# Transformer block with two gated FFNs around a two-branch attention mixer

A Trainium2 kernel in Tile, and a series of changes to it. Each change is traced through the code, then its result is given.

The kernel runs a gated FFN, a mixer and a second gated FFN on a 1024 by 1024 activation. Matrix operands are split into a rounded F32R part and a remainder, and `mm3` adds three products of them per block in PSUM; the FFNs form block sums and differences so that seven block products do the work of eight. In the mixer, units 0 to 3 compute stick-breaking attention (`sb_weights`, `sb_out`) and units 4 to 7 differential attention (`da_weights`, `da_out`), each step's output being carried into the next step, after that step's score matmuls. The outputs, normalised in `da_out`, are stored to the DRAM tile `y_d`, which is loaded back half by half for the merge. Tile derives the semaphores from the order of the code, and the pools' tags and `bufs` bound how many tiles of each kind are alive.

## The inputs

The reference program's inputs, by name, type and shape:

~~~text
x: float32 [1, 1024, 1024]
c: float32 [1, 1024]
w_ada: float32 [1, 1024, 9216]
b_ada: float32 [1, 9216]
norm_pre: float32 [1, 3, 1024]
norm_post: float32 [1, 3, 1024]
ffn1_w_gate: float32 [1, 1024, 2816]
ffn1_w_up: float32 [1, 1024, 2816]
ffn1_w_down: float32 [1, 2816, 1024]
w_in: float32 [1, 1024, 5120]
da_lambda_q1: float32 [1, 64]
da_lambda_k1: float32 [1, 64]
da_lambda_q2: float32 [1, 64]
da_lambda_k2: float32 [1, 64]
da_subln: float32 [1, 128]
w_branch_sb: float32 [1, 512, 1024]
w_branch_da: float32 [1, 512, 1024]
w_out: float32 [1, 1024, 1024]
ffn2_w_gate: float32 [1, 1024, 2816]
ffn2_w_up: float32 [1, 1024, 2816]
ffn2_w_down: float32 [1, 2816, 1024]
~~~

## The kernel

This version passes the check below. Parts that the changes do not touch are left out, as marked.

~~~python
import math
from contextlib import ExitStack
import numpy as np
import concourse.bacc as bacc
import concourse.bass as bass
import concourse.tile as tile
from concourse import mybir
from concourse.bass_utils import run_bass_kernel_spmd
from concourse.masks import make_identity
F32 = mybir.dt.float32
F32R = mybir.dt.float32r
BF16 = mybir.dt.bfloat16
AF = mybir.ActivationFunctionType
ALU = mybir.AluOpType
PSUM = bass.MemoryType.PSUM
DRAM = bass.MemoryType.DRAM
P = 128
D = 1024
S = 1024
NK = D // P
NT = S // P
HALF = 512
DFF = 2816
NFF = DFF // P
EPS = 1e-6
NEG = -1e30
DA_HEADS = 4
HD = 64
LAMBDA_INIT = 0.8 - 0.6 * math.exp(-0.3 * 0)
NPAIR = NFF // 2
ROWS = 4
QT = 13
NFIRST = 3
STEPS = ((6, 8, 10), (0, 3, 6, 9), (1, 3, 5, 7), (2, 6, 9), (2, 5, 8), (4, 6, 8))
STG = 6
SB = 6
EXP_LN_TABLE = 6
SCALE = 1.0 / math.sqrt(HD)
def build(ctx, tc, A, out):
    nc = tc.nc
    V, ACT, PE, POOL, SP = nc.vector, nc.scalar, nc.tensor, nc.gpsimd, nc.sync
    const = ctx.enter_context(tc.tile_pool(name="const", bufs=1))
    dram = ctx.enter_context(tc.tile_pool(name="dram", bufs=1, space=DRAM))
    upool = ctx.enter_context(tc.tile_pool(name="upool", bufs=1))
    wpool = ctx.enter_context(tc.tile_pool(name="wpool", bufs=1))
    extra = {}
    mpool = ctx.enter_context(tc.tile_pool(name="mpool", bufs=1))
    ident = const.tile([P, P], F32, name="ident")
    make_identity(nc, ident)
    ones = const.tile([P, P], F32, name="ones")
    V.memset(ones, 1.0)
    colsT = const.tile([P, 128], F32, name="colsT")
    badaT, npreT, npostT = colsT[:, :72], colsT[:, 72:96], colsT[:, 96:120]
    few = const.tile([P, 24], F32, name="few")
    eps, lnb, warm = (few[:, n:n + 1] for n in range(3))
    V.memset(eps, EPS)
    V.memset(lnb, -32.0 * math.log(2.0))
    h_dram = [dram.tile([NT, P, D], F32, name=f"h_dram{i}") for i in range(2)]
    def bank_bufs(tag):
        return {"bufs": 6} if tag == "pa" else {}
    c_dram = dram.tile([1, D], F32, name="c_dram")
    def mod_sum(w, c, col, add, scale=1.0):
        return V.tensor_tensor_reduce(out=w, in0=w, in1=c, scale=scale, scalar=add, op0=ALU.mult, op1=ALU.add, accum_out=col)
    def mod_col(mp, j, c, add, scale=None):
        t = const.tile([P, NK], F32, name=f"modcol{j}")
        for k in range(NK):
            w = mp.tile([P, D], F32, name="wada", tag="row", bufs=ROWS - 1)
            SP.dma_start(w, A["wada"][j * NK + k])
            mod_sum(w, c, t[:, k:k + 1], add[:, k:k + 1], 1.0 if scale is None else scale[:, k:k + 1])
            yield
        return t
    def pre_cols(i):
        return badaT[:, (3 * i + 1) * NK:(3 * i + 2) * NK], npreT[:, i * NK:(i + 1) * NK]
    def post_cols(i):
        return badaT[:, (3 * i + 2) * NK:(3 * i + 3) * NK], npostT[:, i * NK:(i + 1) * NK]
    def prepare_pre(i):
        add, scale = pre_cols(i)
        return V.scalar_tensor_tensor(add, add, 1.0, scale, ALU.add, ALU.mult)
    def prepare_cols():
        for i in range(3):
            if i > 0:
                prepare_pre(i)
            add, scale = post_cols(i)
            V.tensor_scalar_mul(scale, scale, 1.0 if i == 1 else 0.5)
            V.tensor_mul(add, add, scale)
    def silu_c(mp):
        c = mp.tile([P, D], F32, name="csil", tag="csil")
        SP.dma_start(c, c_dram.broadcast_to([P, D]))
        return c
    def mods(mp, i, c):
        b = yield from mod_col(mp, 3 * i, c, badaT[:, 3 * i * NK:(3 * i + 1) * NK])
        a = yield from mod_col(mp, 3 * i + 1, c, *pre_cols(i))
        ab[i] = a, b
    def mod_gate(mp, i, c):
        g = yield from mod_col(mp, 3 * i + 2, c, *post_cols(i))
        row = dram.tile([1, D], F32, name=f"g_dram{i}")
        SP.dma_start(row.rearrange("o (k p) -> p (o k)", p=P), g)
        gates[i] = row.broadcast_to([P, D])
    ab, gates = {}, {}
    after = []
    started = []
    made = []
    def split(src, pool=None, tag="ws", bufs=4, eng=V):
        raw = wpool.tile([P, D], F32, name="raw", tag="raw", bufs=2)
        SP.dma_start(raw, src)
        h = (pool or wpool).tile([P, D], F32R, name="wsH", tag=tag + "H", bufs=bufs)
        l = (pool or wpool).tile([P, D], F32R, name="wsL", tag=tag + "L", bufs=bufs)
        made[:] = ACT.copy(h, raw).ins, eng.tensor_sub(l, raw, h.bitcast(F32)).ins
        return h, l
    def rstd_of(src, parts=1):
        junk = mpool.tile([P, D + 64], BF16, name="junk", tag="junk", bufs=1)
        ss = mpool.tile([P, 2], F32, name="ss", tag="ss", bufs=4)
        w = D // parts
        for n in range(parts):
            ACT.activation(junk[:, n * w:(n + 1) * w], src[:, n * w:(n + 1) * w], AF.Square, scale=1.0 / 32.0, accum_out=ss[:, n:n + 1])
        if parts == 2:
            V.tensor_add(ss[:, 0:1], ss[:, 0:1], ss[:, 1:2])
        sq = mpool.tile([P, 1], F32, name="sq", tag="sq", bufs=4)
        ACT.activation(sq, ss[:, 0:1], AF.Sqrt, bias=eps)
        r = mpool.tile([P, 1], F32, name="rs", tag="rs", bufs=4)
        V.reciprocal(r, sq)
        return r
    def u_tile(c, k, half):
        pool = upool if half == 0 else extra["u1"]
        return pool.tile([P, HALF], F32R, name=f"u{c}{k}_{half}", tag=f"u{c}{k}_{half}")
    U, kept = {}, {}
    def pre_norm(src, eng=V):
        r = rstd_of(src)
        if eng is ACT:
            ACT.mul(src, src, r)
        else:
            eng.tensor_scalar_mul(src, src, r)
    def modulate(mp, ps, k, half, ab, mtag="u32", bufs=3, eng=V):
        a, b = ab
        u32 = mp.tile([P, HALF], F32, name="u32", tag=mtag, bufs=bufs)
        ACT.activation(u32, ps, AF.Identity, bias=b[:, k:k + 1], scale=a[:, k:k + 1])
        H, L = u_tile("H", k, half), u_tile("L", k, half)
# ... lines 138 to 140 left out
    def transposed(psum, hn, k, half, tag):
        ps = psum.tile([P, HALF], F32, name="tps", tag=tag, **bank_bufs(tag))
        for q in range(4):
            PE.transpose(ps[:, q * P:(q + 1) * P], hn[4 * half + q][:, k * P:(k + 1) * P], ident)
        return ps
    def transpose_half(mp, psum, hn, half, ab, ks=range(NK), tag="gu", **kw):
        for k in ks:
            modulate(mp, transposed(psum, hn, k, half, tag), k, half, ab, **kw)
            yield
    def mm3(ps, pairs):
        n = len(pairs)
        for i, ((aH, aL), (bH, bL)) in enumerate(pairs):
            PE.matmul(ps, aH, bH, start=i == 0, stop=False)
            PE.matmul(ps, aH, bL, start=False, stop=False)
            PE.matmul(ps, aL, bH, start=False, stop=i == n - 1)
    def wproj(ps, w, half):
        H, L = w
        mm3(ps, [((H[:, k * P:(k + 1) * P], L[:, k * P:(k + 1) * P]), U[k, half]) for k in range(NK)])
    def rstds(pool, srcs):
        n = len(srcs)
        ss = pool.tile([P, 4], F32, name="ss4", tag="ss4", bufs=2)
        for j, src in enumerate(srcs):
            junk = mpool.tile([P, D + 64], BF16, name="junk", tag="junk", bufs=1)
            ACT.activation(junk[:, :D], src, AF.Square, scale=1.0 / 32.0, accum_out=ss[:, j:j + 1])
            yield
        sq = pool.tile([P, 4], F32, name="sq4", tag="sq4", bufs=2)
        ACT.activation(sq[:, :n], ss[:, :n], AF.Sqrt, bias=eps)
        r = pool.tile([P, 4], F32, name="rs4", tag="rs4", bufs=2)
        V.reciprocal(r[:, :n], sq[:, :n])
        return r
    def post_norm_tile(y, g, res, dst, parts=1, tail=False):
        r = rstd_of(y, parts)
        cuts = [slice(0, HALF), slice(HALF, D)] if tail else [slice(0, D)]
        for c in cuts:
            V.scalar_tensor_tensor(y[:, c], y[:, c], r, g[:, c], ALU.mult, ALU.mult)
        for c in cuts:
            V.tensor_add(y[:, c], y[:, c], res[:, c])
            SP.dma_start(dst[:, c], y[:, c])
    def halves(pool, src, tag, bufs, w=HALF, eng=V):
        h = pool.tile([P, w], F32R, name=tag + "H", tag=tag + "H", bufs=bufs)
        l = pool.tile([P, w], F32R, name=tag + "L", tag=tag + "L", bufs=bufs)
        n = src.shape[1]
        h, l = h[:, :n], l[:, :n]
        ACT.copy(h, src)
        eng.tensor_sub(l, src, h.bitcast(F32))
        return h, l
    def take_first(hn, q):
        return V.tensor_sub(hn[q][:, :HALF], hn[4 + q][:, :HALF], hn[q][:, :HALF])
    def half1_blocks(pools, fp, psum, hn, abi, tag, taken=None):
        a, b = abi
        def operands(pool, names):
            for n in names:
                TB[n] = [[pool.tile([P, HALF], F32R, name=f"{n}{hl}", tag=f"{n}{hl}", bufs=4) for _ in range(4)] for hl in "HL"]
        operands(pools[0], ("T2", "B22", "T1"))
        if taken is not hn:
            for q in range(4):
                take_first(hn, q)
        def tile(n):
            return fp.tile([P, HALF], F32, name=n, tag="q", bufs=QT)
        def put(n, j, t):
            h, l = TB[n]
            h, l = h[j], l[j]
            ACT.copy(h, t)
            V.tensor_sub(l, t, h.bitcast(F32))
        def block(n, k, half, scale, bias, tag):
            t = tile(n)
            ACT.activation(t, transposed(psum, hn, k, half, tag), AF.Identity, bias=bias, scale=scale)
            return t
        b22, t2, early = [], [], set()
        for j in range(4):
            t1 = block("t1", j, 0, a[:, j:j + 1], 0.0, "pa")
            b22.append(block("b22", j + 4, 1, a[:, j + 4:j + 5], b[:, j + 4:j + 5], tag))
            t2.append(tile("t2"))
            V.tensor_sub(t2[j], b22[j], t1)
            put("T2", j, t2[j])
            put("T1", j, t1)
            if j in kept:
                V.tensor_sub(t2[j], kept.pop(j), t2[j])
                early.add(j)
            yield
        yield
# ... lines 222 to 236 left out
    TB = {}
    def first_half(n, j):
        return U[j, 0] if n == "B11" else U[j + 4, 0]
    def product(ps, w, bs, first, blocks=range(4)):
        H, L = w
# ... lines 242 to 247 left out
    class Matrix:
        def __init__(self, fp, psum, src, gate):
            self.fp, self.psum, self.src, self.gate = fp, psum, src, gate
            self.c, self.w, self.parts = {}, None, None
        def load(self, raw=None, **kw):
            wH, wL = self.raw_halves(self.src[:, 0:2], raw, **kw)
            self.w = {"A11": (wH[:, :HALF], wL[:, :HALF]), "A12": (wH[:, HALF:], wL[:, HALF:])}
        def raw_halves(self, src, raw, **kw):
            if raw is None:
                raw = wpool.tile([P, 2, HALF], F32, name="raw", tag="raw", bufs=2)
                SP.dma_start(raw, src)
            self.r1 = raw
            return halves(wpool, raw.rearrange("p a b -> p (a b)"), "ws", 4, D, **kw)
        def sums(self, late, again, tag="s"):
            r1 = self.r1
            if again:
                pool, t = (wpool, "raw") if tag == "s" else (late, "r0")
                r1 = pool.tile([P, 2, HALF], F32, name="raw", tag=t, bufs=2)
                SP.dma_start(r1, self.src[:, 0:2])
            r2 = self.r2 = self.fp.tile([P, 2, HALF], F32, name="raw2", tag="raw2", bufs=2)
            SP.dma_start(r2, self.src[:, 2:4])
            s21 = late.tile([P, 2, HALF], F32, name="s21", tag=tag, bufs=4)
            self.s34 = s34 = late.tile([P, 2, HALF], F32, name="s34", tag=tag, bufs=4)
            V.tensor_add(s21[:, 1], r2[:, 0], r2[:, 1])
            V.tensor_sub(s21[:, 0], s21[:, 1], r1[:, 0])
            H = wpool.tile([P, D], F32R, name="wsH", tag="wsH", bufs=4)
            L = wpool.tile([P, D], F32R, name="wsL", tag="wsL", bufs=4)
# ... lines 275 to 283 left out
        def sums34(self):
            H, L = halves(wpool, self.s34.rearrange("p a b -> p (a b)"), "ws", 4, D)
            self.w["S3"], self.w["S4"] = (H[:, :HALF], L[:, :HALF]), (H[:, HALF:], L[:, HALF:])
        def last(self):
            self.w["A22"] = halves(wpool, self.r2[:, 1], "ws", 4, D)
        def q(self):
            return self.fp.tile([P, HALF], F32, name="q", tag="q", bufs=QT)
# ... lines 291 to 298 left out
        def start_parts(self):
            self.bank = self.psum.tile([P, HALF], F32, name="bank", tag="pa", bufs=6)
# ... lines 301 to 306 left out
            b = self.psum.tile([P, HALF], F32, name="bank2", tag=tag, bufs=bufs)
# ... lines 308 to 315 left out
        def copy11(self):
            self.c11 = self.q()
            return ACT.copy(self.c11, self.bank)
# ... lines 319 to 326 left out
        def start(self):
            self.part(8)
        def p6(self):
            product(self.bank, self.w["S2"], block_of("T2"), False)
            self.c12 = self.q()
            ACT.copy(self.c12, self.bank)
        def p5(self):
            self.b = self.psum.tile([P, HALF], F32, name="bank2", tag="pb", bufs=1)
            product(self.b, self.w["S1"], block_of("T1"), True)
            self.c22 = self.q()
            self.copied = ACT.copy(self.c22, self.b)
        def p7(self):
            product(self.bank, self.w["S3"], block_of("T3"), False)
            self.added = V.tensor_add(self.c22, self.bank, self.c22)
            self.out("C22", self.c22)
        def p3(self):
            product(self.b, self.w["S4"], block_of("B22"), False)
            V.tensor_add(self.c12, self.b, self.c12)
            self.out("C12", self.c12)
        def p4(self):
            product(self.bank, self.w["A22"], block_of("T4"), False)
            self.out("C21", self.bank)
    def block_of(n):
        H, L = TB[n]
        return lambda k: (H[k], L[k])
    def rest(late, m, between=None):
# ... lines 353 to 361 left out
        m.p4()
    def rest_first(late, ms, done):
        for i, m in enumerate(ms[:2]):
            if i:
# ... lines 366 to 391 left out
    def hidden(late, c, hs, hd):
        a11, a12, a21, a22 = hs["C11"], hs["C21"], hs["C12"], hs["C22"]
        s21 = late.tile([P, 2, HALF], F32, name="s21", tag="s", bufs=4)
        s34 = late.tile([P, 2, HALF], F32, name="s34", tag="s", bufs=4)
# ... lines 396 to 399 left out
        for n, t in (("A11", a11), ("A12", a12), ("A22", a22)):
            hd[n, c] = dram.tile([P, HALF], F32, name=f"hd_{n}_{c}_{len(hd)}")
# ... lines 402 to 404 left out
    def store_queue(c):
        return POOL if c == NPAIR - 1 else SP
    def both(hd, n0, n1, c, t):
        d = dram.tile([P, 2, HALF], F32, name=f"d_{n0}_{c}")
        hd[n0, c], hd[n1, c] = d[:, 0], d[:, 1]
        store_queue(c).dma_start(d, t)
    def down_sums(fp, late, src, c, hd):
        r1 = wpool.tile([P, 2, HALF], F32, name="raw", tag="raw", bufs=2)
        SP.dma_start(r1, src[:, 0:2])
        r2 = fp.tile([P, 2, HALF], F32, name="raw2", tag="raw2", bufs=2)
        SP.dma_start(r2, src[:, 2:4])
        t21 = late.tile([P, 2, HALF], F32, name="t21", tag="s", bufs=4)
        t34 = late.tile([P, 2, HALF], F32, name="t34", tag="s", bufs=4)
# ... lines 418 to 423 left out
    def ffn(wg, wu, wd, start, pending, steps_fn, per_pair, steps2_fn, i, res_src, dst):
        hd = {}
        with tc.tile_pool(name="ffa", bufs=1, side="left", reuse_waits="tile") as fp, \
                tc.tile_pool(name="ffa_ps", bufs=1, space=PSUM, reuse_waits="tile") as psum:
            mats = {}
            def pair(c):
                g = Matrix(fp, psum, A[wg][c], None)
                mats[c] = g, Matrix(fp, psum, A[wu][c], g)
                return mats[c]
            first = [m for c in range(NFIRST) for m in pair(c)]
            start(fp, psum, first)
            with tc.tile_pool(name="fft", bufs=1, side="left", reuse_waits="tile") as tp, ExitStack() as more:
# ... lines 436 to 441 left out
                with tc.tile_pool(name="ffs", bufs=1, side="left", reuse_waits="tile") as sp:
# ... lines 443 to 446 left out
                pools.append(more.enter_context(tc.tile_pool(name="fft2", bufs=1, side="left", reuse_waits="tile")))
# ... lines 448 to 454 left out
                with tc.tile_pool(name="late", bufs=1, side="right", reuse_waits="tile") as late:
# ... lines 456 to 470 left out
                            def between(m=m, c=c):
                                with tc.issue_after(m.summed.ins):
                                    hidden(late, c - 1, mats[c - 1][1].c, hd)
                                    if c == NFIRST + 1:
                                        down_sums(fp, late, A[wd][NFIRST - 1], NFIRST - 1, hd)
# ... lines 476 to 482 left out
        with tc.tile_pool(name="ffb0", bufs=1, side="left", reuse_waits="tile") as np_, \
                tc.tile_pool(name="ffb", bufs=1, side="left", reuse_waits="tile") as fp, \
                tc.tile_pool(name="nrm", bufs=1, side="left", reuse_waits="tile") as nrm, \
                tc.tile_pool(name="ffb_ps", bufs=4, space=PSUM, reuse_waits="tile") as psum:
            grow = np_.tile([P, D], F32, name="grow", tag="grow")
# ... lines 488 to 492 left out
            B = {"B11": 0, "B21": 2, "B22": 3}
            loads = []
            after[:] = [loads]
            def raw(n, c, cols=slice(0, HALF)):
                t = fp.tile([P, HALF], F32, name="stg", tag="stg", bufs=STG)[:, cols]
                loads.append(SP.dma_start(t, (A[wd][c][:, B[n]] if n in B else hd[n, c])[:, cols]))
                return t
            def mm(ps, s, t, ts, first, last, check, part=(0, 1, 2)):
                (sH, sL), (tH, tL) = s, t
                for n, (a, b) in enumerate(((sH, tH), (sH, tL), (sL, tH))):
                    if n in part:
                        PE.matmul(ps, a[:, ts], b, start=first and n == 0, stop=last and n == 2, skip_group_check=not check)
# ... lines 505 to 508 left out
            def finish(t):
                res = np_.tile([P, D], F32, name="res", tag="res", bufs=res_bufs)
# ... lines 511 to 515 left out
            def finish_all(ts):
                res, late = {}, []
                def load_res(t):
                    res[t] = np_.tile([P, D], F32, name="res", tag="res", bufs=res_bufs)
                    SP.dma_start(res[t], res_src(t))
                def moved():
                    with tc.issue_after(loads[-1].ins):
                        while late:
                            late.pop(0)()
# ... lines 525 to 546 left out
            for p, (sn, tn, bk) in enumerate((("A11", "B11", "A"), ("A12", "B21", "B"), ("S2", "T2", "A"), ("S1", "T1", "B"),
                                              ("S4", "B22", "B"), ("S3", "T3", "A"), ("A22", "T4", "A"))):
                if p in (0, 1, 3):
                    banks[bk] = [psum.tile([P, HALF], F32, name="bank" + bk, tag="p" + bk) for _ in range(4)]
# ... lines 551 to 555 left out
                if p < 6:
                    for c in range(NPAIR):
# ... lines 558 to 565 left out
                        if p == 5:
                            next(due, None)
                        def block(c, s, t, ms=range(4), **kw):
                            for m in ms:
                                mm(bank[m], s, t, slice(m * P, (m + 1) * P), fresh and c == 0, c == NPAIR - 1, fresh, **kw)
# ... lines 571 to 644 left out
    def open_y():
        ypool[:] = [yp.enter_context(tc.tile_pool(name="ypool", bufs=1, side="right", reuse_waits="tile"))]
    def y_tile(t):
        return ypool[0].tile([P, D], F32, name=f"y{t}", tag=f"y{t}")
    open_y()
    xt = []
    def load_x(t):
        xt.append(y_tile(t))
        SP.dma_start(xt[t], A["x"][t * P:(t + 1) * P, :])
    def start0(fp, psum, mats):
        with tc.tile_pool(name="ff0", bufs=1, side="left", reuse_waits="tile") as sp:
            start0_(sp, fp, psum, mats)
    def start0_(sp, fp, psum, mats):
        ccol = sp.tile([P, NK], F32, name="ccol", tag="ccol")
# ... lines 659 to 666 left out
        def queue(engine, f, *args, **kw):
            with tc.issue_after(queued[engine]) if engine in queued else ExitStack():
                i = f(*args, **kw)
            queued[engine] = i.ins
            return i
        def on_v(f, *args, **kw):
            return queue("V", f, *args, **kw)
        def on_a(f, *args, **kw):
            return queue("A", f, *args, **kw)
        c = sp.tile([P, D], F32, name="csil", tag="csil")
        spread = []
        for h in range(2):
            ps = psum.tile([P, HALF], F32, name="cps", tag="pa", bufs=6)
# ... lines 680 to 682 left out
        acol = const.tile([P, NK], F32, name="acol0")
        bcol = const.tile([P, NK], F32, name="bcol0")
        ab[0] = acol, bcol
        rows, raws = {}, {}
        def load_row(j):
            rows[j] = sp.tile([P, D], F32, name="w0", tag="row", bufs=10)
            SP.dma_start(rows[j], A["wada"][j])
        def load_raw(i):
            raws[i] = sp.tile([P, 2, HALF], F32, name="raw0", tag="raw0", bufs=4)
            SP.dma_start(raws[i], mats[i].src[:, 0:2])
# ... lines 693 to 699 left out
        def shift(k):
            return on_v(mod_sum, rows[k], c, bcol[:, k:k + 1], badaT[:, k:k + 1])
        def scale(k):
            add, mul = pre_cols(0)
            return on_v(mod_sum, rows[NK + k], c, acol[:, k:k + 1], add[:, k:k + 1], mul[:, k:k + 1])
        ss = sp.tile([P, NT], F32, name="ss8", tag="ss8")
        sq = sp.tile([P, NT], F32, name="sq8", tag="sq8")
        rs = sp.tile([P, NT], F32, name="rs8", tag="rs8")
        def square(t):
            junk = mpool.tile([P, D + 64], BF16, name="junk", tag="junk", bufs=1)
            on_a(ACT.activation, junk[:, :D], xt[t], AF.Square, scale=1.0 / 32.0, accum_out=ss[:, t:t + 1])
        def root(t0, t1):
            on_a(ACT.activation, sq[:, t0:t1], ss[:, t0:t1], AF.Sqrt, bias=eps)
        def inverse(t0, t1):
            on_v(V.reciprocal, rs[:, t0:t1], sq[:, t0:t1])
        def normed(t, engine):
            if engine is ACT:
                on_a(ACT.mul, xt[t], xt[t], rs[:, t:t + 1])
            else:
                on_v(V.tensor_scalar_mul, xt[t], xt[t], rs[:, t:t + 1])
        def weights(m, raw):
            H, L = (wpool.tile([P, D], F32R, name="ws" + n, tag="ws" + n, bufs=4) for n in "HL")
# ... lines 722 to 746 left out
        for k in range(NK):
            pool, tag, bufs = (sp, "u32", 3) if k < 4 else (fp, "q", QT)
            u32 = pool.tile([P, HALF], F32, name="u32", tag=tag, bufs=bufs)
# ... lines 750 to 752 left out
            H, L = u_tile("H", k, 0), u_tile("L", k, 0)
# ... lines 754 to 803 left out
    def start_half(fp, psum, mats):
        pass
    def pending0(pools, fp, psum, tag):
        return half1_blocks(pools, fp, psum, xt, ab[0], tag, xt)
# ... lines 808 to 814 left out
    def steps1b(mp):
        yield from mods(mp, 2, silu_c(mp))
    def steps2(mp):
        yield from mod_gate(mp, 2, silu_c(mp))
    def no_steps(mp):
        yield
# ... lines 821 to 825 left out
def mixer(e):
# ... lines 827 to 831 left out
    V, ACT, PE, POOL, SP = nc.vector, nc.scalar, nc.tensor, nc.gpsimd, nc.sync
    split, mm3, wproj, ident = n.split, n.mm3, n.wproj, n.ident
    g_d = dram.tile([2, NK, P, S], F32, name="g_d")
    y_d = dram.tile([2, 2, 2, P, 2, HALF], F32, name="y_d")
    stack0, stack = ExitStack(), ExitStack()
    n.extra["u1"] = stack0.enter_context(tc.tile_pool(name="u1", bufs=1, side="left", reuse_waits="tile"))
    with tc.tile_pool(name="mixa", bufs=1, side="left", reuse_waits="tile") as pa, \
            tc.tile_pool(name="mix_ps", bufs=2, space=PSUM, reuse_waits="tile") as psum, stack:
        lo, hi = slice(0, HD), slice(HD, P)
        class Job:
            def __init__(self, srcs):
                self.srcs = srcs
                self.order = (0, 1)
                self.w = None
                self.it = None
            def load(self):
                if self.w is None:
                    self.w = [split(s) for s in self.srcs]
            def step(self):
                if self.it is None:
                    self.load()
                    self.it = self.run()
                return next(self.it, self) is not self
# ... lines 855 to 864 left out
            def columns(self, half):
                ps = psum.tile([P, HALF], F32, name="pps", tag="gu")
                H, L = self.w[0]
                yield from self.product(ps, [((H[:, k * P:(k + 1) * P], L[:, k * P:(k + 1) * P]), U[k, half]) for k in range(NK)])
                return ps
            def run(self):
                for half in self.order:
                    yield from self.half(half)
                    yield
        class QJob(Job):
            def __init__(self, block, scale):
                super().__init__([A["win"][block]])
                self.scale = scale
            def half(self, half):
                if half == 0:
                    self.out = pa.tile([P, 2, S], F32R, name="q", tag="q", bufs=2)
# ... lines 881 to 886 left out
        class KJob(Job):
            def __init__(self, block):
                super().__init__([A["win"][block]])
            def half(self, half):
                if half == 0:
                    self.out = (pa.tile([P, 2, S], F32R, name="kd", tag="kd", bufs=2),
                                pa.tile([P, 2, S], F32R, name="kl", tag="kl", bufs=2))
# ... lines 894 to 901 left out
        class GateJob(Job):
            def __init__(self, gi, c):
                super().__init__([A["win"][24 + gi * 8 + c]])
                self.dst = g_d[gi, c]
            def half(self, half):
                ps = yield from self.columns(half)
                gt = pa.tile([P, HALF], F32, name="gt", tag="gt", bufs=2)
                ACT.copy(gt, ps)
                SP.dma_start(self.dst[:, half * HALF:(half + 1) * HALF], gt)
        class VJob(Job):
            def __init__(self, branch, c):
                super().__init__([A["wv"][branch, c, kh] for kh in range(2)])
                self.sb = branch == 0
            def half(self, half):
                if half == 0:
                    self.out = pa.tile([P, NT, 4, 2, HD] if self.sb else [P, NT, 2, 256], F32R, name="v", tag="v")
                v = self.out
                for t in range(4 * half, 4 * half + 4):
                    ts = slice((t % 4) * P, (t % 4 + 1) * P)
                    ps = psum.tile([P, HALF], F32, name="vps", tag="z", bufs=3)[:, :256]
# ... lines 922 to 929 left out
                    H, L = (v[:, t, :, 0], v[:, t, :, 1]) if self.sb else (v[:, t, 0], v[:, t, 1])
# ... lines 931 to 939 left out
        def advance(n):
            if n > 0 and keep[0]:
                with tc.issue_after(last_pe[0].ins):
                    advance_(n)
            else:
                advance_(n)
# ... lines 946 to 954 left out
        def qk(q, k, i, qb, c0, c1):
            z = psum.tile([P, HALF], F32, name="z", tag="z", bufs=3)[:, :c1 - c0]
# ... lines 957 to 961 left out
        def pieces(qb):
            L = (qb + 1) * P
            return L, [(c0, min(c0 + HALF, L)) for c0 in range(0, L, HALF)]
        hook = [None]
        def av(w0, w1, j, fill):
            def transpose(g):
                ps = psum.tile([P, 2, 256], F32, name="trp", tag="tr", bufs=2)
                for i in range(2):
                    kb = 2 * g + i
                    ks = slice(kb * P, (kb + 1) * P)
                    if kb <= 2 * j:
                        PE.transpose(ps[:, i, :P], w0[:, ks], ident)
                    last_pe[0] = PE.transpose(ps[:, i, P:] if kb <= 2 * j else ps[:, i, :P], w1[:, ks], ident)
                tH = mp.tile([P, 2, 256], F32R, name="tH", tag="tH", bufs=3)
                tL = mp.tile([P, 2, 256], F32R, name="tL", tag="tL", bufs=3)
                ps, h, l = (t.rearrange("p a b -> p (a b)")[:, :HALF if g < j else 3 * P] for t in (ps, tH, tL))
                ACT.copy(h, ps)
                V.tensor_sub(l, ps, h.bitcast(F32))
                return tH, tL
            def group(low, g, t):
                for i in range(2):
                    kb = 2 * g + i
                    last = kb == 2 * j + 1
                    qs = slice(P, 256) if last else slice(0, 256)
                    mms(low, kb, t[:, i, :P] if last else t[:, i], qs, kb == 0 and not low, last and low == 1)
            def hooked():
                if hook[0] is not None:
                    hook[0]()
                    hook[0] = None
# ... lines 991 to 1006 left out
        def run_av(it, mms):
            try:
                it.send(mms)
            except StopIteration:
                pass
        def y_dst(branch, k, rows, j):
            return y_d[branch, j // 2, k // 2, rows, k % 2, (j % 2) * 256:(j % 2 + 1) * 256]
        def sb_weights(hp, par, j, q, k, fill):
            ws = []
            for qb in (2 * j, 2 * j + 1):
                L, cuts = pieces(qb)
                be = mp.tile([P, S], F32, name="be", tag="wa", bufs=4)
                f = mp.tile([P, S], F32, name="f", tag="wb", bufs=2)
                for c0, c1 in cuts:
                    z = qk(q, k, par, qb, c0, c1)
                    if c1 == L:
                        PE.matmul(z[:, c1 - P - c0:], identb, mask_sb, start=False, stop=True, skip_group_check=True)
                    ACT.activation(be[:, c0:c1], z, AF.Sigmoid)
                    last_act[0] = ACT.activation(f[:, c0:c1], z, AF.Sigmoid, scale=-1.0)
                    fill(1)
                yield
                fr = f[:, :L][:, ::-1]
                V.tensor_tensor_scan(fr, fr, fr, 1.0, ALU.mult, ALU.bypass)
                V.tensor_mul(be[:, :L - 1], be[:, :L - 1], f[:, 1:L])
                ws.append(be)
            yield ws
        def sb_out(hp, par, j, it, vt, fill):
            h = 2 * hp + par
            pav = psum.tile([P, HALF], F32, name="pav", tag="av", bufs=1)
            def mms(low, kb, w, qs, first, last):
                PE.matmul(pav[:, qs], vt[:, kb, h % 4].rearrange("p a d -> p (a d)"), w, start=first, stop=last)
            run_av(it, mms)
            y = mp.tile([P, 256], F32, name="ysb", tag="y32", bufs=2)
            ACT.copy(y[:HD], pav[hi, :256])
            V.tensor_add(y[:HD], pav[lo, :256], y[:HD])
            SP.dma_start(y_dst(0, hp, (lo, hi)[par], j), y[:HD])
        def da_weights(h, j, q, k, fill):
            slope = 2.0 ** (-8.0 * (h + 1) / DA_HEADS)
            ws = []
            for qb in (2 * j, 2 * j + 1):
                L, cuts = pieces(qb)
                es, rs = [], []
                for m in range(2):
                    ex = mp.tile([P, S], F32, name="ex", tag="wa" if m == 0 else "wb", bufs=4 if m == 0 else 2)
                    mx = mp.tile([P, 2], F32, name="mx", tag="mx", bufs=4)
                    for i, (c0, c1) in enumerate(cuts):
                        z = qk(q, k, m, qb, c0, c1)
                        V.tensor_tensor_reduce(out=ex[:, c0:c1], in0=z, in1=dist[:, S - L + c0:S - L + c1], op0=ALU.subtract,
                                               op1=ALU.max, scale=1.0, scalar=NEG, accum_out=mx[:, i:i + 1])
                        fill(1)
                    nm = mp.tile([P, 1], F32, name="nm", tag="nm", bufs=4)
# ... lines 1058 to 1060 left out
                    sm = mp.tile([P, 1], F32, name="sm", tag="sm", bufs=4)
                    ACT.activation(ex[:, :L], ex[:, :L], AF.Exp, bias=nm, scale=slope, accum_out=sm)
                    r = mp.tile([P, 1], F32, name="r", tag="r", bufs=4)
                    V.reciprocal(r, sm)
                    es.append(ex)
                    rs.append(r)
                r2 = mp.tile([P, 1], F32, name="r2", tag="r2", bufs=4)
                V.tensor_mul(r2, rs[1], lam)
                V.tensor_scalar_mul(es[1][:, :L], es[1][:, :L], r2)
                V.scalar_tensor_tensor(es[0][:, :L], es[0][:, :L], rs[0], es[1][:, :L], ALU.mult, ALU.subtract)
                ws.append(es[0])
            return ws
        def da_out(h, j, it, vt, fill):
            pav = psum.tile([P, HALF], F32, name="pav", tag="av", bufs=1)
            o = pav[:, :256]
            def mms(low, kb, w, qs, first, last):
                cs = slice((h % 2) * P, (h % 2 + 1) * P)
                last_pe[0] = PE.matmul(o[:, qs], vt[:, kb, 0, cs], w, start=first, stop=last)
                if not low:
                    PE.matmul(o[:, qs], vt[:, kb, 1, cs], w, start=False, stop=False)
            run_av(it, mms)
            ms = mp.tile([P, 280], F32, name="ms", tag="ms", bufs=1)[:, :256]
            y = mp.tile([P, 256], F32, name="yda", tag="y32", bufs=2)
            ACT.activation(ms, o, AF.Square)
            ACT.copy(y, o)
            fill(1)
            pn = psum.tile([P, HALF], F32, name="pn", tag="z", bufs=3)[:, :256]
            PE.matmul(pn, n.ones, ms, start=True, stop=True)
            V.tensor_scalar(ms, pn, 1.0 / P, EPS, ALU.mult, ALU.add)
            ln = mp.tile([P, 256], F32, name="ln", tag="ln", bufs=1)
            ACT.activation(ln, ms, AF.Ln, scale=2.0 ** -64)
            ACT.activation(ln, ln, AF.Exp, scale=-0.5, bias=n.lnb)
            V.tensor_mul(ms, ms, ln)
            V.tensor_mul(ms, ms, ln)
            V.tensor_scalar(ms, ms, -0.5, 1.5, ALU.mult, ALU.add)
            V.scalar_tensor_tensor(ln, ln, subs, ms, ALU.mult, ALU.mult)
            V.tensor_mul(y, y, ln)
            SP.dma_start(y_dst(1, h, slice(0, P), j), y)
        def qk_jobs(u):
            if u < 4:
                return QJob(u, SCALE), KJob(4 + u)
            h = u - 4
            slope = 2.0 ** (-8.0 * (h + 1) / DA_HEADS)
            return QJob(12 + h, SCALE / slope), KJob(16 + h)
        cur = qk_jobs(0)
        vjob = VJob(0, 0)
        first = [cur[0], cur[1], vjob]
        with tc.issue_after(n.after[0][10 * NPAIR].ins):
            for job in first:
                job.load()
        half1 = n.pending(pa, psum, tag="tr", mtag="gt", bufs=2)
        for half in range(2):
            for job in first:
                for i, _ in enumerate(job.half(half)):
                    if half == 0 and job is vjob and i >= 32 and i % 8 == 0:
                        next(half1, None)
            if half == 0:
                list(half1)
        n.yp.close()
        mp = stack.enter_context(tc.tile_pool(name="mixb", bufs=1, side="right", reuse_waits="tile"))
        identb = mp.tile([P, P], BF16, name="identb")
        V.tensor_copy(identb, ident)
        mask_sb = mp.tile([P, P], BF16, name="mask_sb")
        SP.dma_start(mask_sb, A["mask_sb"])
        dist = mp.tile([P, S], F32, name="dist")
        SP.dma_start(dist, A["dist"])
        subT = mp.tile([P, 16], F32, name="subT")[:, :1]
        SP.dma_start(subT, A["subT"])
        subs = mp.tile([P, 1], F32, name="subs")
        V.tensor_scalar_mul(subs, subT, 1.0 - LAMBDA_INIT)
        lam = mp.tile([P, 1], F32, name="lam")
        e2 = []
        for i in range(2):
            lq = mp.tile([P, HD], F32, name=f"lq{i}", tag="lq", bufs=2)
            SP.dma_start(lq, A[f"lq{i + 1}"].broadcast_to([P, HD]))
            lk = mp.tile([P, HD], F32, name=f"lk{i}", tag="lk", bufs=2)
            SP.dma_start(lk, A[f"lk{i + 1}"].broadcast_to([P, HD]))
            V.tensor_mul(lq, lq, lk)
            d = mp.tile([P, 1], F32, name=f"ld{i}")
            V.reduce_sum(d, lq, axis=mybir.AxisListType.X)
            ex = mp.tile([P, 1], F32, name=f"le{i}")
            ACT.activation(ex, d, AF.Exp)
            e2.append(ex)
        V.tensor_sub(lam, e2[0], e2[1])
        V.tensor_scalar_add(lam, lam, LAMBDA_INIT)
# ... lines 1146 to 1151 left out
        for u in range(8):
            sb = u < 4
            if u == 4:
                with tc.issue_after(last_act[0].ins):
                    load = ACT.add_instruction(mybir.InstLoadActFuncSet(
                        name=nc.get_next_instruction_name(), engine=ACT.engine, act_func_set_id=EXP_LN_TABLE))
                order.enter_context(tc.issue_after(load.ins if hasattr(load, "ins") else load))
            unit_jobs = []
            nxt = None
# ... lines 1161 to 1163 left out
            for _ in range(n_gates[u]):
                unit_jobs.append(gates.pop(0))
            jobs.extend(unit_jobs)
            total = 48 * len(jobs) - (24 if u == 7 else 0)
            steps = [(par, j) for par in range(2) for j in range(NT // 2)] if sb else [(0, j) for j in range(NT // 2)]
            wt = [.5, .5, .5, 1, 3] if u == 7 else [1] * (len(steps) + 1)
            points = sum(wt[si + 1] * (2 * (j + 1) + (not sb)) + wt[si] * sum(len(pieces(qb)[1]) for qb in (2 * j, 2 * j + 1)) * (1 if sb else 2)
                         for si, (_, j) in enumerate(steps))
            done[0] = 0
            seen = [0]
            def fill(n):
                seen[0] += n * wt[si]
                advance(max(0, min(total, int(total * seen[0] / points)) - done[0]))
            q, k = cur[0].out, cur[1].out
            if u == 7:
                y0 = [pa.tile([P, 2, 2, HALF], F32, name="y0", tag=t, bufs=2) for t in ("q", "kd")]
# ... lines 1180 to 1182 left out
            for si, (par, j) in enumerate(steps):
                if sb:
                    blocks = sb_weights(u, par, j, q, k, fill)
                    next(blocks)
                if carry is not None:
                    next(carry[0])
                if sb:
                    next(blocks)
                    done_ws = []
                    hook[0] = lambda: done_ws.append(next(blocks))
                else:
                    ws = da_weights(u - 4, j, q, k, fill)
                if carry is not None:
                    carry[1]()
                if sb:
                    if hook[0] is not None:
                        hook[0]()
                        hook[0] = None
# ... lines 1201 to 1210 left out
            if u == 7:
                si = len(steps)
                next(carry[0])
                carry[1]()
            if nxt is not None:
# ... lines 1216 to 1223 left out
        def y_halves(src, br, kp):
            row = []
            for i in range(2):
                H, L = n.u_tile("H", br * 4 + kp * 2 + i, 1), n.u_tile("L", br * 4 + kp * 2 + i, 1)
                ACT.copy(H, src[:, i])
                V.tensor_sub(L, src[:, i], H.bitcast(F32))
                row.append((H, L))
            return row
        ys0 = [[x for kp in range(2) for x in y_halves(y0[br][:, kp], br, kp)] for br in range(2)]
    n.open_y()
    with stack0, tc.tile_pool(name="mrg", bufs=1, side="left", reuse_waits="tile") as mp, \
            tc.tile_pool(name="mrg_ps", bufs=4, space=PSUM, reuse_waits="tile") as psum:
        hn = []
        grow = mp.tile([P, D], F32, name="grow1", tag="grow")
        SP.dma_start(grow, n.gates[1])
        for half in range(2):
            sl = slice(half * HALF, (half + 1) * HALF)
            ys = [] if half else ys0
            behind = ExitStack()
            if half:
                for ins in turn:
                    behind.enter_context(tc.issue_after(ins))
            with behind:
                for br in range(2 * half):
                    row = []
                    for kp in range(2):
                        raw = mp.tile([P, 2, HALF], F32, name="yraw", tag="yraw", bufs=2)
                        SP.dma_start(raw, y_d[br, half, kp])
                        row += y_halves(raw, br, kp)
                    ys.append(row)
            mT = []
            for c2 in range(NK // 2):
                wb = [split(A[w][c2]) for w in ("wbs", "wbd")]
                for ci in range(2):
                    c = 2 * c2 + ci
                    parts = []
                    for br in range(2):
                        wH, wL = wb[br]
                        gt = mp.tile([P, HALF], F32, name="gt2", tag="gt2", bufs=4)
# ... lines 1263 to 1265 left out
                        ps = psum.tile([P, HALF], F32, name="bps", tag="gu")
# ... lines 1267 to 1271 left out
                    mH = mp.tile([P, HALF], F32R, name="mH", tag=f"mH{c}")
                    mL = mp.tile([P, HALF], F32R, name="mL", tag=f"mL{c}")
# ... lines 1274 to 1277 left out
            for q in range(2):
# ... lines 1279 to 1284 left out
                for t in range(4):
                    ts = slice(t * P, (t + 1) * P)
                    ps = psum.tile([P, HALF], F32, name="ops", tag="y")
# ... lines 1288 to 1291 left out
                    if q == 1:
                        tt = 4 * half + t
                        res = mp.tile([P, D], F32, name="res2", tag="res2", bufs=2)
# ... lines 1295 to 1309 left out
    def cols(w, n):
        k, m = w.shape
        return f(w.reshape(k // P, P, m // n, n).transpose(2, 1, 0, 3).reshape(m // n, P, (k // P) * n))
# ... lines 1313 to 1335 left out
def kernel(**inputs):
# ... lines 1337 to 1339 left out
    A = {}
    for name, a in arrays.items():
        A[name] = nc.dram_tensor("in_" + name, a.shape, mybir.dt.from_np(a.dtype), kind="ExternalInput").ap()
    o = nc.dram_tensor("out_0", (S, D), F32, kind="ExternalOutput").ap()
# ... lines 1344 to 1349 left out
~~~

## The check

Each version is built for the chip and then run in the instruction-level simulator with its race detector on. The run must end, and the outputs must be finite and agree with the reference within bounds. A version can fail by a data race (a PSUM bank conflict among them), a semaphore race, a deadlock, NaN or inf, wrong values, a read of memory that it has not written, or a refusal by the build. The simulator fills memory that was never written with NaN and refuses most reads of bytes that still belong to an earlier tile. Tile gives a tile its slot at its first write; tiles of one tag take their slots in the order in which the code first writes them, while other ready work may be reordered; a deadlock over slots is found when the kernel is built.

## Change 1, to the kernel above

~~~diff
--- before.py
+++ after.py
@@ -47,8 +47,8 @@
     mpool = ctx.enter_context(tc.tile_pool(name="mpool", bufs=1))
     ident = const.tile([P, P], F32, name="ident")
     make_identity(nc, ident)
-    ones = const.tile([P, P], F32, name="ones")
-    V.memset(ones, 1.0)
+    ones = const.tile([P, P], F32R, name="ones")
+    V.memset(ones.bitcast(F32), 1.0)
     colsT = const.tile([P, 128], F32, name="colsT")
     badaT, npreT, npostT = colsT[:, :72], colsT[:, 72:96], colsT[:, 96:120]
     few = const.tile([P, 24], F32, name="few")
@@ -1044,6 +1044,8 @@
             slope = 2.0 ** (-8.0 * (h + 1) / DA_HEADS)
             ws = []
             for qb in (2 * j, 2 * j + 1):
+                if qb % 2:
+                    next_norm()
                 L, cuts = pieces(qb)
                 es, rs = [], []
                 for m in range(2):
@@ -1079,23 +1081,35 @@
                 if not low:
                     PE.matmul(o[:, qs], vt[:, kb, 1, cs], w, start=False, stop=False)
             run_av(it, mms)
-            ms = mp.tile([P, 280], F32, name="ms", tag="ms", bufs=1)[:, :256]
             y = mp.tile([P, 256], F32, name="yda", tag="y32", bufs=2)
-            ACT.activation(ms, o, AF.Square)
+            sq = mp.tile([P, 256], F32, name="sq", tag="ln", bufs=1)
+            msH = mp.tile([P, 256], F32R, name="msH", tag="msH", bufs=1)
+            msL = mp.tile([P, 280], F32R, name="msL", tag="ms", bufs=1)[:, :256]
+            ACT.activation(sq, o, AF.Square)
+            ACT.copy(msH, sq)
             ACT.copy(y, o)
+            V.tensor_sub(msL, sq, msH.bitcast(F32))
             fill(1)
-            pn = psum.tile([P, HALF], F32, name="pn", tag="z", bufs=3)[:, :256]
-            PE.matmul(pn, n.ones, ms, start=True, stop=True)
-            V.tensor_scalar(ms, pn, 1.0 / P, EPS, ALU.mult, ALU.add)
-            ln = mp.tile([P, 256], F32, name="ln", tag="ln", bufs=1)
-            ACT.activation(ln, ms, AF.Ln, scale=2.0 ** -64)
-            ACT.activation(ln, ln, AF.Exp, scale=-0.5, bias=n.lnb)
-            V.tensor_mul(ms, ms, ln)
-            V.tensor_mul(ms, ms, ln)
-            V.tensor_scalar(ms, ms, -0.5, 1.5, ALU.mult, ALU.add)
-            V.scalar_tensor_tensor(ln, ln, subs, ms, ALU.mult, ALU.mult)
-            V.tensor_mul(y, y, ln)
-            SP.dma_start(y_dst(1, h, slice(0, P), j), y)
+            def norm():
+                pn = psum.tile([P, HALF], F32, name="pn", tag="z", bufs=3)[:, :256]
+                PE.matmul(pn, n.ones, msH, start=True, stop=False)
+                PE.matmul(pn, n.ones, msL, start=False, stop=True)
+                ms = mp.tile([P, 280], F32, name="ms", tag="ms", bufs=1)[:, :256]
+                V.tensor_scalar(ms, pn, 1.0 / P, EPS, ALU.mult, ALU.add)
+                ln = mp.tile([P, 256], F32, name="ln", tag="ln", bufs=1)
+                ACT.activation(ln, ms, AF.Ln, scale=2.0 ** -64)
+                ACT.activation(ln, ln, AF.Exp, scale=-0.5, bias=n.lnb)
+                V.tensor_mul(ms, ms, ln)
+                V.tensor_mul(ms, ms, ln)
+                V.tensor_scalar(ms, ms, -0.5, 1.5, ALU.mult, ALU.add)
+                V.scalar_tensor_tensor(ln, ln, subs, ms, ALU.mult, ALU.mult)
+                V.tensor_mul(y, y, ln)
+                SP.dma_start(y_dst(1, h, slice(0, P), j), y)
+            norms.append(norm)
+        norms = []
+        def next_norm():
+            if norms:
+                norms.pop(0)()
         def qk_jobs(u):
             if u < 4:
                 return QJob(u, SCALE), KJob(4 + u)
@@ -1130,10 +1144,10 @@
         V.tensor_scalar_mul(subs, subT, 1.0 - LAMBDA_INIT)
         lam = mp.tile([P, 1], F32, name="lam")
         e2 = []
+        lqk = mp.tile([P, 4 * HD], F32, name="lqk", tag="ln", bufs=1)
         for i in range(2):
-            lq = mp.tile([P, HD], F32, name=f"lq{i}", tag="lq", bufs=2)
+            lq, lk = lqk[:, 2 * i * HD:(2 * i + 1) * HD], lqk[:, (2 * i + 1) * HD:(2 * i + 2) * HD]
             SP.dma_start(lq, A[f"lq{i + 1}"].broadcast_to([P, HD]))
-            lk = mp.tile([P, HD], F32, name=f"lk{i}", tag="lk", bufs=2)
             SP.dma_start(lk, A[f"lk{i + 1}"].broadcast_to([P, HD]))
             V.tensor_mul(lq, lq, lk)
             d = mp.tile([P, 1], F32, name=f"ld{i}")
@@ -1212,6 +1226,7 @@
                 si = len(steps)
                 next(carry[0])
                 carry[1]()
+                next_norm()
             if nxt is not None:
                 while any(x in jobs for x in nxt):
                     advance(1)
~~~

The change splits the squares in da_out into msH and msL, multiplies them by an F32R ones, and defers that product and the rest of the normalisation to closures in norms, called from da_weights and once after the last carry. Two things are to be checked: whether every closure in norms runs so that all of y_d is stored, and whether each closure reads msH and msL before a later da_out takes their slots.

Units 4 to 7 take four steps each, so `da_weights` and `da_out` both run 16 times. Each `da_weights` meets one odd `qb` and calls `next_norm()` once. Within a step `da_weights` stands before `carry[1]()`, the output of the step before, and unit 4's first carry is still unit 3's. The first two calls find `norms` empty; the other 14 run closures 0 to 13. The call after the last `carry[1]()` pops closure 14. Closure 15, appended by that last `da_out`, never runs.

Closures 0 to 13 each stand in front of the next `da_out`. Closure 14 stands behind `da_out` 15, but its matmuls need only `n.ones`, a slot for `pn` and the `msH` and `msL` of `da_out` 14, and the new `msH` and `msL` wait for those reads. Closure 14's `ms` and `ln` then follow the `V.tensor_sub` of `da_out` 15, whose `msL` no closure reads. The slots hold.

Closure 15 is h = 3, j = 3, so its `y_dst` is `y_d[1, 1, 1, :, 1, 256:512]`, 128 rows by 256 columns that no other line stores. In half 1, `SP.dma_start(raw, y_d[br, half, kp])` with `br` and `kp` 1 loads them unwritten, and the simulator's NaN enters the merge.

Verdict: it produces NaN or inf.

Result: the version produced NaN or inf.

~~~text
NonfiniteError: y_d_6029 has 32768 nan elements, 25%
~~~

## Change 2, to the kernel above

~~~diff
--- before.py
+++ after.py
@@ -47,8 +47,8 @@
     mpool = ctx.enter_context(tc.tile_pool(name="mpool", bufs=1))
     ident = const.tile([P, P], F32, name="ident")
     make_identity(nc, ident)
-    ones = const.tile([P, P], F32, name="ones")
-    V.memset(ones, 1.0)
+    ones = const.tile([P, P], F32R, name="ones")
+    V.memset(ones.bitcast(F32), 1.0)
     colsT = const.tile([P, 128], F32, name="colsT")
     badaT, npreT, npostT = colsT[:, :72], colsT[:, 72:96], colsT[:, 96:120]
     few = const.tile([P, 24], F32, name="few")
@@ -1044,6 +1044,8 @@
             slope = 2.0 ** (-8.0 * (h + 1) / DA_HEADS)
             ws = []
             for qb in (2 * j, 2 * j + 1):
+                if qb % 2:
+                    next_norm()
                 L, cuts = pieces(qb)
                 es, rs = [], []
                 for m in range(2):
@@ -1079,23 +1081,35 @@
                 if not low:
                     PE.matmul(o[:, qs], vt[:, kb, 1, cs], w, start=False, stop=False)
             run_av(it, mms)
-            ms = mp.tile([P, 280], F32, name="ms", tag="ms", bufs=1)[:, :256]
             y = mp.tile([P, 256], F32, name="yda", tag="y32", bufs=2)
-            ACT.activation(ms, o, AF.Square)
+            sq = mp.tile([P, 256], F32, name="sq", tag="ln", bufs=1)
+            msH = mp.tile([P, 256], F32R, name="msH", tag="msH", bufs=1)
+            msL = mp.tile([P, 280], F32R, name="msL", tag="ms", bufs=1)[:, :256]
+            ACT.activation(sq, o, AF.Square)
+            ACT.copy(msH, sq)
             ACT.copy(y, o)
+            V.tensor_sub(msL, sq, msH.bitcast(F32))
             fill(1)
-            pn = psum.tile([P, HALF], F32, name="pn", tag="z", bufs=3)[:, :256]
-            PE.matmul(pn, n.ones, ms, start=True, stop=True)
-            V.tensor_scalar(ms, pn, 1.0 / P, EPS, ALU.mult, ALU.add)
-            ln = mp.tile([P, 256], F32, name="ln", tag="ln", bufs=1)
-            ACT.activation(ln, ms, AF.Ln, scale=2.0 ** -64)
-            ACT.activation(ln, ln, AF.Exp, scale=-0.5, bias=n.lnb)
-            V.tensor_mul(ms, ms, ln)
-            V.tensor_mul(ms, ms, ln)
-            V.tensor_scalar(ms, ms, -0.5, 1.5, ALU.mult, ALU.add)
-            V.scalar_tensor_tensor(ln, ln, subs, ms, ALU.mult, ALU.mult)
-            V.tensor_mul(y, y, ln)
-            SP.dma_start(y_dst(1, h, slice(0, P), j), y)
+            def norm():
+                pn = psum.tile([P, HALF], F32, name="pn", tag="z", bufs=3)[:, :256]
+                PE.matmul(pn, n.ones, msH, start=True, stop=False)
+                PE.matmul(pn, n.ones, msL, start=False, stop=True)
+                ms = mp.tile([P, 280], F32, name="ms", tag="ms", bufs=1)[:, :256]
+                V.tensor_scalar(ms, pn, 1.0 / P, EPS, ALU.mult, ALU.add)
+                ln = mp.tile([P, 256], F32, name="ln", tag="ln", bufs=1)
+                ACT.activation(ln, ms, AF.Ln, scale=2.0 ** -64)
+                ACT.activation(ln, ln, AF.Exp, scale=-0.5, bias=n.lnb)
+                V.tensor_mul(ms, ms, ln)
+                V.tensor_mul(ms, ms, ln)
+                V.tensor_scalar(ms, ms, -0.5, 1.5, ALU.mult, ALU.add)
+                V.scalar_tensor_tensor(ln, ln, subs, ms, ALU.mult, ALU.mult)
+                V.tensor_mul(y, y, ln)
+                SP.dma_start(y_dst(1, h, slice(0, P), j), y)
+            norms.append(norm)
+        norms = []
+        def next_norm():
+            if norms:
+                norms.pop(0)()
         def qk_jobs(u):
             if u < 4:
                 return QJob(u, SCALE), KJob(4 + u)
@@ -1130,10 +1144,10 @@
         V.tensor_scalar_mul(subs, subT, 1.0 - LAMBDA_INIT)
         lam = mp.tile([P, 1], F32, name="lam")
         e2 = []
+        lqk = mp.tile([P, 4 * HD], F32, name="lqk", tag="ln", bufs=1)
         for i in range(2):
-            lq = mp.tile([P, HD], F32, name=f"lq{i}", tag="lq", bufs=2)
+            lq, lk = lqk[:, 2 * i * HD:(2 * i + 1) * HD], lqk[:, (2 * i + 1) * HD:(2 * i + 2) * HD]
             SP.dma_start(lq, A[f"lq{i + 1}"].broadcast_to([P, HD]))
-            lk = mp.tile([P, HD], F32, name=f"lk{i}", tag="lk", bufs=2)
             SP.dma_start(lk, A[f"lk{i + 1}"].broadcast_to([P, HD]))
             V.tensor_mul(lq, lq, lk)
             d = mp.tile([P, 1], F32, name=f"ld{i}")
~~~

The change splits da_out's squares into msH and msL and moves the normalisation and its store to closures in norms, which da_weights calls at odd qb through next_norm. Two things are to be checked: whether each da_out finds the single slots of tags ln, msH and ms released by the previous closure, and whether every part of y_d that the merge reads has been stored by a closure.

`da_out` n writes `sq` in tag `ln`, then `msH` and `msL`; closure n reads the last two and takes `ms` and `ln` again. `da_weights` calls `next_norm()` at its one odd `qb`, before that step's `carry[1]()`, so closures 0 to 13 each stand in front of the next `da_out`. The `msH` and `msL` of `da_out` 14 have no reader after `V.tensor_sub(msL, sq, msH.bitcast(F32))`, because closure 14 is never called, so `da_out` 15 finds their slots free. The slots hold throughout.

Units 4 to 7 have four steps each: 16 `da_weights`, 16 `da_out`, 16 closures. In unit 4 the first carry is unit 3's, and the first `da_out` follows the second `da_weights`, so two calls meet an empty list. Fourteen closures run.

Closures 14 and 15 belong to h = 3, j = 2 and j = 3. Their `y_dst` ranges are columns 0:256 and 256:512 of `y_d[1, 1, 1, :, 1]`, and nothing else stores there. In half 1 `SP.dma_start(raw, y_d[br, half, kp])` loads that block, so it reads unwritten bytes, NaN in the simulator.

Verdict: it produces NaN or inf.

Result: the version produced NaN or inf.

~~~text
NonfiniteError: y_d_6029 has 65536 nan elements, 50%
~~~

## Change 3, to the kernel above

This one passes the check and is taken as given; later changes start from it.

~~~diff
--- before.py
+++ after.py
@@ -47,8 +47,8 @@
     mpool = ctx.enter_context(tc.tile_pool(name="mpool", bufs=1))
     ident = const.tile([P, P], F32, name="ident")
     make_identity(nc, ident)
-    ones = const.tile([P, P], F32, name="ones")
-    V.memset(ones, 1.0)
+    ones = const.tile([P, P], F32R, name="ones")
+    V.memset(ones.bitcast(F32), 1.0)
     colsT = const.tile([P, 128], F32, name="colsT")
     badaT, npreT, npostT = colsT[:, :72], colsT[:, 72:96], colsT[:, 96:120]
     few = const.tile([P, 24], F32, name="few")
@@ -1044,6 +1044,8 @@
             slope = 2.0 ** (-8.0 * (h + 1) / DA_HEADS)
             ws = []
             for qb in (2 * j, 2 * j + 1):
+                if qb % 2:
+                    next_norm()
                 L, cuts = pieces(qb)
                 es, rs = [], []
                 for m in range(2):
@@ -1079,23 +1081,35 @@
                 if not low:
                     PE.matmul(o[:, qs], vt[:, kb, 1, cs], w, start=False, stop=False)
             run_av(it, mms)
-            ms = mp.tile([P, 280], F32, name="ms", tag="ms", bufs=1)[:, :256]
             y = mp.tile([P, 256], F32, name="yda", tag="y32", bufs=2)
-            ACT.activation(ms, o, AF.Square)
+            sq = mp.tile([P, 256], F32, name="sq", tag="ln", bufs=1)
+            msH = mp.tile([P, 256], F32R, name="msH", tag="msH", bufs=1)
+            msL = mp.tile([P, 280], F32R, name="msL", tag="ms", bufs=1)[:, :256]
+            ACT.activation(sq, o, AF.Square)
+            ACT.copy(msH, sq)
             ACT.copy(y, o)
+            V.tensor_sub(msL, sq, msH.bitcast(F32))
             fill(1)
-            pn = psum.tile([P, HALF], F32, name="pn", tag="z", bufs=3)[:, :256]
-            PE.matmul(pn, n.ones, ms, start=True, stop=True)
-            V.tensor_scalar(ms, pn, 1.0 / P, EPS, ALU.mult, ALU.add)
-            ln = mp.tile([P, 256], F32, name="ln", tag="ln", bufs=1)
-            ACT.activation(ln, ms, AF.Ln, scale=2.0 ** -64)
-            ACT.activation(ln, ln, AF.Exp, scale=-0.5, bias=n.lnb)
-            V.tensor_mul(ms, ms, ln)
-            V.tensor_mul(ms, ms, ln)
-            V.tensor_scalar(ms, ms, -0.5, 1.5, ALU.mult, ALU.add)
-            V.scalar_tensor_tensor(ln, ln, subs, ms, ALU.mult, ALU.mult)
-            V.tensor_mul(y, y, ln)
-            SP.dma_start(y_dst(1, h, slice(0, P), j), y)
+            def norm():
+                pn = psum.tile([P, HALF], F32, name="pn", tag="z", bufs=3)[:, :256]
+                PE.matmul(pn, n.ones, msH, start=True, stop=False)
+                PE.matmul(pn, n.ones, msL, start=False, stop=True)
+                ms = mp.tile([P, 280], F32, name="ms", tag="ms", bufs=1)[:, :256]
+                V.tensor_scalar(ms, pn, 1.0 / P, EPS, ALU.mult, ALU.add)
+                ln = mp.tile([P, 256], F32, name="ln", tag="ln", bufs=1)
+                ACT.activation(ln, ms, AF.Ln, scale=2.0 ** -64)
+                ACT.activation(ln, ln, AF.Exp, scale=-0.5, bias=n.lnb)
+                V.tensor_mul(ms, ms, ln)
+                V.tensor_mul(ms, ms, ln)
+                V.tensor_scalar(ms, ms, -0.5, 1.5, ALU.mult, ALU.add)
+                V.scalar_tensor_tensor(ln, ln, subs, ms, ALU.mult, ALU.mult)
+                V.tensor_mul(y, y, ln)
+                SP.dma_start(y_dst(1, h, slice(0, P), j), y)
+            norms.append(norm)
+        norms = []
+        def next_norm():
+            if norms:
+                norms.pop(0)()
         def qk_jobs(u):
             if u < 4:
                 return QJob(u, SCALE), KJob(4 + u)
@@ -1130,10 +1144,10 @@
         V.tensor_scalar_mul(subs, subT, 1.0 - LAMBDA_INIT)
         lam = mp.tile([P, 1], F32, name="lam")
         e2 = []
+        lqk = mp.tile([P, 4 * HD], F32, name="lqk", tag="ln", bufs=1)
         for i in range(2):
-            lq = mp.tile([P, HD], F32, name=f"lq{i}", tag="lq", bufs=2)
+            lq, lk = lqk[:, 2 * i * HD:(2 * i + 1) * HD], lqk[:, (2 * i + 1) * HD:(2 * i + 2) * HD]
             SP.dma_start(lq, A[f"lq{i + 1}"].broadcast_to([P, HD]))
-            lk = mp.tile([P, HD], F32, name=f"lk{i}", tag="lk", bufs=2)
             SP.dma_start(lk, A[f"lk{i + 1}"].broadcast_to([P, HD]))
             V.tensor_mul(lq, lq, lk)
             d = mp.tile([P, 1], F32, name=f"ld{i}")
@@ -1210,8 +1224,10 @@
                     carry = it, lambda j=j, it=it, u=u, vt=vjob.out, fill=fill: da_out(u - 4, j, it, vt, fill)
             if u == 7:
                 si = len(steps)
+                next_norm()
                 next(carry[0])
                 carry[1]()
+                next_norm()
             if nxt is not None:
                 while any(x in jobs for x in nxt):
                     advance(1)
~~~

## Change 4, on top of change 3

~~~diff
--- before.py
+++ after.py
@@ -1044,8 +1044,6 @@
             slope = 2.0 ** (-8.0 * (h + 1) / DA_HEADS)
             ws = []
             for qb in (2 * j, 2 * j + 1):
-                if qb % 2:
-                    next_norm()
                 L, cuts = pieces(qb)
                 es, rs = [], []
                 for m in range(2):
~~~

The change removes the next_norm call at odd qb from da_weights, leaving the two calls around the last carry when u is 7. Two things are to be checked: whether the remaining calls run every closure that da_out appends to norms, so that y_d is fully stored, and whether msH, msL and y of a waiting closure still hold their slots when it reads them.

Sixteen `da_out` calls, numbered 0 to 15, append 16 closures. The first `next_norm()` stands after 15 of them and pops closure 0; the second pops closure 1. Closures 2 to 15 would leave `y_d` unstored, but the build meets the slots first.

The one `msH` slot stays with `da_out` 0 until closure 0's matmul into `pn`. `da_out` 1 writes `sq` but cannot write `msH`, so its `sq` keeps the one `ln` slot. `da_out` 2 cannot write `sq`, so its `pav` keeps the one `av` slot. `da_out` 3 has j = 3, four groups: three fill the `tH` slots, waiting for `pav`; the fourth keeps one `tr` tile and unit 5's first group the other.

Unit 5's weights for j = 1 and j = 2 then cannot be transposed, and their four `ex` fill tag `wa`. At j = 3 `ex` has no slot, so its reduce does not read `z`, later reduces need the same `ex` or queue behind it in tag `mx`, and three unread tiles fill tag `z`. `pn` is of tag `z` too and comes after them in the code. Closure 0's matmul, which alone frees `msH`, waits on the chain that starts at `msH`.

Verdict: it deadlocks.

Result: the version deadlocked.

~~~text
DeadlockException: Deadlock detected!
Tile msH_10309 (needed by I-10312, InstTensorCopy from kernel.py::1087) is waiting for a slot of tag 'msH' (without tag= or offset=, a tile's tag is its name) of pool 'mixb' (bufs=1); all of that tag's slots are held by msH_10123.
Tile sq_10505 (needed by I-10508, InstActivation from kernel.py::1086) is waiting for a slot of tag 'ln' of pool 'mixb' (bufs=1); all of that tag's slots are held by sq_10308.
Tile pav_10618 (needed by I-10643, InstMatmult from kernel.py::1078) is waiting for a slot of tag 'av' of pool 'mix_ps' (bufs=1); all of that tag's slots are held by pav_10440.
[cut]
~~~
